# A change to a kernel

A Trainium2 kernel in raw Bass. Each change is traced through the code before it is run; then its result is given, and at the end why.

## The inputs

From the reference program:

~~~python
D_MODEL = 1024
BATCH = 1
SEQ = 512
DEPTH = 2
HEAD_DIM = 64
NSA_HEADS = 8
NSA_KV_GROUPS = 1
NSA_HPG = NSA_HEADS // NSA_KV_GROUPS
SB_HEADS = 4
SB_HEAD_DIM = 128
ROPE_THETA = 500000.0
ROT_DIM = HEAD_DIM // 4
CMP_BLOCK = 32
CMP_STRIDE = 16
CMP_HIDDEN = 256
SEL_BLOCK = 64
SEL_TOP_N = 8
WINDOW = 512
Q_BLOCK = 128
D_FF = 4 * D_MODEL
RMS_EPS = 1e-6
NSA_W = NSA_HEADS * HEAD_DIM
KV_W = NSA_KV_GROUPS * HEAD_DIM
SB_W = SB_HEADS * SB_HEAD_DIM
IN_W = NSA_W + 6 * KV_W + 3 * NSA_HEADS + 3 * SB_W + 2 * D_MODEL
GRID_W = 64
CTX_LEN = 256
N_MIXERS = 2
D_FF_2 = 4 * D_MODEL
N_MOD = 6
NORM_EPS = 1e-6
MLA_HEADS = 8
MLA_NOPE = 128
MLA_ROPE = 64
MLA_V = 128
MLA_Q_RANK = 384
MLA_KV_RANK = 256
ROPE_BASE = 10000.0
GLA_HEADS = 4
GLA_DK = D_MODEL // 2 // GLA_HEADS
GLA_DV = D_MODEL // GLA_HEADS
GLA_GATE_RANK = 16
GLA_TAU = 16.0
GLA_CHUNK = 64
_drawn_inputs = setup_inputs
def setup_inputs(seed=0):
    out = dict(first_inputs(seed))
    for name, value in second_inputs(seed + 1).items():
        if name != "x":
            out[name + "_2"] = value
    return out
def setup_inputs(seed=0):
    import zlib
    import numpy as np
    out = dict(_drawn_inputs(seed))
    spreads = {}
    factors = {'ctx_2': 2.671,
     'norm_g_2': 5.792,
     'mla_g_q_2': 8.0,
     'mla_g_kv_2': 8.0,
     'gla_b_gate_2': 6.349,
     'gla_g_o_2': 8.0}
    for name, (base, spread) in spreads.items():
        noise = np.random.default_rng([zlib.crc32(name.encode()), seed]).standard_normal(out[name].shape)
        drawn = base * np.exp(spread * noise) if base else spread * noise
        out[name] = jnp.asarray(drawn.astype(out[name].dtype))
    for name, factor in factors.items():
        out[name] = (out[name] * factor).astype(out[name].dtype)
    return out
~~~

## The kernel

This version passes the check below. Parts that the changes do not touch are left out, as marked.

~~~python
from contextlib import ExitStack, contextmanager
import numpy as np
import concourse.bass as bass
from concourse import mybir
F32 = mybir.dt.float32
F32R = mybir.dt.float32r
I32 = mybir.dt.int32
U32 = mybir.dt.uint32
ALU = mybir.AluOpType
ACT = mybir.ActivationFunctionType
AX_X = mybir.AxisListType.X
P = 128
# ... lines 13 to 22 left out
HEADS = 8
# ... lines 24 to 36 left out
U_ADA = 24
ADA_PER = U_ADA // (HEADS // 2)
# ... lines 39 to 102 left out
def split_lo(dve, k, n, width=UNIT, it=0, per=0):
    dve.wait_ge(k.w_hi, n + 1 + per * it)
    dve.tensor_tensor(k.wlo[:, n % 2, 0:width], k.raw[:, n % 2, 0:width],
                      k.whi[:, n % 2, 0:width].bitcast(F32), ALU.subtract).then_inc(k.w_lo, 1)
def unit_ready(pe, k, n, it=0, per=0):
# ... lines 108 to 135 left out
    def __init__(self, k, name, src, kt, tok, bank, it=0, sems=None):
        self.k, self.src, self.kt, self.tok, self.bank, self.it = k, src, kt, tok, bank, it
# ... lines 138 to 151 left out
    def act_all(self, act, before=None):
# ... lines 153 to 190 left out
class Normed:
    def __init__(self, k, name, norm, hi, lo, parts):
        self.k, self.norm, self.hi, self.lo, self.parts = k, norm, hi, lo, parts
        self.scaled, self.hi_done, self.lo_done = [k.sem(f"{name}_{s}") for s in ("scaled", "hi_done", "lo_done")]
    def dve(self, dve):
# ... lines 196 to 198 left out
        def lo(t):
            dve.wait_ge(self.hi_done, np_ * (t + 1))
            for c0, w, scale, shift in self.parts:
                src = k.sqt[:, t % 2, c0:c0 + w]
                hi = self.hi[:, t, c0:c0 + w].bitcast(F32)
                dst = self.lo[:, t, c0:c0 + w]
                if shift is None:
                    dve.tensor_tensor(dst, src, hi, ALU.subtract).then_inc(self.lo_done, 1)
                else:
                    dve.scalar_tensor_tensor(dst, src, shift[:, t:t + 1], hi, ALU.add,
                                             ALU.subtract).then_inc(self.lo_done, 1)
        for t in range(kt):
            if t >= 2:
                dve.wait_ge(self.lo_done, np_ * (t - 1))
# ... lines 213 to 216 left out
            if t >= 1:
                lo(t - 1)
        lo(kt - 1)
# ... lines 220 to 227 left out
    def pe_wait(self, pe, t):
        pe.wait_ge(self.lo_done, len(self.parts) * (t + 1))
# ... lines 230 to 437 left out
                last = pe.matmul(k.ps[:, 2048:2048 + NC], b.w2[:, 0, h, :], b.hid[:, 0, h, 0:NC], start=h == 0, stop=h == 1)
            last.then_inc(outs_ready, 1)
            pe.wait_ge(copied, 2)
            for h in range(2):
                last = pe.matmul(k.ps[0:NC, 2560:2560 + 64], b.hid[:, 1, h, 0:NC], b.w2[:, 1, h, 0:64], start=h == 0, stop=h == 1)
            last.then_inc(outs_ready, 1)
        @block.scalar
        def _(act):
            for c in range(2):
                act.wait_ge(hidden, c + 1)
                act.activation(b.hid_row[:, c, :], k.ps[0:NC, c * 512:c * 512 + 256], ACT.Gelu_apprx_tanh).then_inc(gelu, 1)
            for c in range(2):
                act.wait_ge(turned, c + 1)
                src = k.ps[:, 1024 + 512 * c:1024 + 512 * c + 2 * NCP].rearrange("p (h c) -> p h c", c=NCP)
                act.activation(b.hid[:, c, :, 0:NC], src[:, :, 0:NC], ACT.Copy).then_inc(copied, 1)
            act.wait_ge(outs_ready, 1)
            act.activation(b.kc[:, 0:NC], k.ps[:, 2048:2048 + NC], ACT.Copy)
            act.wait_ge(outs_ready, 2)
            act.activation(b.vc[0:NC, :], k.ps[0:NC, 2560:2560 + 64], ACT.Copy)
def stage_cmp_attention(nc, k, b):
    scored, masked, expd, probs, flipped, chain = (
        k.sem(f"ca_{s}") for s in ("scored", "masked", "exp", "probs", "flipped", "chain"))
    with nc.Block() as block:
        @block.tensor
        def _(pe):
            for t in range(QT):
                for h in range(HEADS):
                    r = slice(64 * (h % 2), 64 * (h % 2) + 64)
                    a = t * 512 + 2048 * (h % 2) + h // 2 * NCP
                    last = pe.matmul(k.ps[:, a:a + NC], b.q[r, h // 2, t * P:(t + 1) * P], b.kc[r, 0:NC],
                                     start=True, stop=True)
                last.then_inc(scored, 1)
            for t in range(QT):
                pe.wait_ge(probs, t + 1)
                for h in range(HEADS):
                    a = t * 512 + 2048 * (h // 4) + h % 4 * P
                    last = pe.transpose(k.ps[0:NC, a:a + P], b.pc[:, t, h, 0:NC], k.c["ident"])
                last.then_inc(flipped, 1)
        @block.vector
        def _(dve):
            n = 0
            def link(ins):
                nonlocal n
                n += 1
                ins.then_inc(chain, 1)
                dve.wait_ge(chain, n)
            for t in range(QT):
                s = b.pc[:, t, :, 0:NC]
                neg = k.c["cmpneg"][:, t * NCP:t * NCP + NC].unsqueeze(1).to_broadcast([P, HEADS // 2, NC])
                vis = k.c["cmpvis"][:, t * NCP:t * NCP + NC].unsqueeze(1).to_broadcast([P, HEADS, NC])
                dve.wait_ge(scored, t + 1)
                for odd in range(2):
                    a = t * 512 + 2048 * odd
                    ps = k.ps[:, a:a + HEADS // 2 * NCP].rearrange("p (h c) -> p h c", c=NCP)[:, :, 0:NC]
                    ins = dve.tensor_tensor(b.pc[:, t, odd:HEADS:2, 0:NC], ps, neg, ALU.add)
                    link(ins)
                link(dve.tensor_reduce(b.cst[:, 0, :], s, AX_X, ALU.max))
                dve.tensor_tensor(s, s, b.cst[:, 0, :].unsqueeze(2).to_broadcast([P, HEADS, NC]),
                                  ALU.subtract).then_inc(masked, 1)
                dve.wait_ge(expd, t + 1)
                link(dve.tensor_reduce(b.cst[:, 1, :], s, AX_X, ALU.add))
                link(dve.reciprocal(b.cst[:, 2, :], b.cst[:, 1, :]))
                gate = b.gate[:, t, :].rearrange("p (h c) -> p h c", c=3)[:, :, 0]
                link(dve.tensor_tensor(b.cst[:, 3, :], b.cst[:, 2, :], gate, ALU.mult))
                link(dve.tensor_tensor(s, s, b.cst[:, 3, :].unsqueeze(2).to_broadcast([P, HEADS, NC]), ALU.mult))
                dve.tensor_tensor(s, s, vis, ALU.mult).then_inc(probs, 1)
        @block.scalar
        def _(act):
            def copy(t):
                act.wait_ge(flipped, t + 1)
                for g in range(2):
                    a = t * 512 + 2048 * g
                    act.activation(b.pct[0:NC, 4 * g:4 * g + 4, t * P:(t + 1) * P],
                                   k.ps[0:NC, a:a + 512].rearrange("p (h q) -> p h q", q=P), ACT.Copy)
            for t in range(QT):
                act.wait_ge(masked, t + 1)
                s = b.pc[:, t, :, 0:NC]
                act.activation(s, s, ACT.Exp, scale=HD ** -0.5).then_inc(expd, 1)
                if t:
                    copy(t - 1)
# ... lines 518 to 524 stand in the diff
    LINKS = 4 * U
    ada_loaded = [k.sem(f"sa_ada_loaded{i}") for i in range(3)]
    HALVES = 2 * ADA_PER
    turns = HEADS // 2
    vcols = lambda br: slice(64 * br, 64 * br + 64)
    with nc.Block() as block:
        @block.sync
        def _(sp):
            def load(n, slot):
                sp.dma_start(b.ada_raw[:, slot, :], ada(n)).then_inc(ada_loaded[slot], 16)
            for n in range(3):
                load(n, n)
            with sp.Fori(0, turns - 1) as it:
                for j in range(HALVES):
                    sp.wait_ge(s["ada_used"], HALVES * it + j + 1)
                    load(HALVES * it + j + 3, j % 3)
            for n in range(HALVES * (turns - 1) + 3, HALVES * turns):
                sp.wait_ge(s["ada_used"], n - 2)
                load(n, n % 3)
# ... lines 544 to 553 stand in the diff
                def scores(u):
                    h, t = u // QT, u % QT
                    w = (t + 1) * P
                    r = slice(64 * h, 64 * h + 64)
                    if u == 0:
                        pe.wait_ge(s["staged"], 2 * it + 1)
                    pe.wait_ge(s["expd"], U * it + max(u - 1, 0))
                    for br in range(2):
                        a = (u % 2) * 1024 + br * 512
                        last = pe.matmul(k.ps[:, a:a + w], b.qst[r, t * P:(t + 1) * P], b.kr[r, br, 0:w],
                                         start=True, stop=True)
                    last.then_inc(s["scored"], 1)
                def flips(u):
                    t = u % QT
                    pe.wait_ge(s["scaled"], U * it + u + 1)
                    pe.wait_ge(s["copied_a"], U * it + u)
                    pe.wait_ge(s["copied_v"], U * it + u)
                    for br in range(2):
                        for j in range(t + 1):
                            a = 2048 + br * 512 + j * P
                            last = pe.transpose(k.ps[:, a:a + P], b.p[:, u % 2, br, j * P:(j + 1) * P], k.c["ident"])
                    last.then_inc(s["flipped"], 1)
                def values(u):
                    h, t = u // QT, u % QT
                    rows = slice(64 * h, 64 * h + 64)
                    out = k.ps[rows, 3072 + t * P:3072 + (t + 1) * P]
                    if u == 0:
                        pe.wait_ge(s["lo_done"], it)
                        pe.wait_ge(s["staged"], 2 * it + 2)
                    pe.matmul(out, b.vc[0:NC, :], b.pcst[:, h, t * P:(t + 1) * P], start=True, stop=False)
                    pe.wait_ge(s["copied_a"], U * it + u + 1)
                    pe.wait_ge(s["copied_v"], U * it + u + 1)
                    for br in range(2):
                        for j in range(t + 1):
                            last = pe.matmul(out, b.v[:, j, vcols(br)], b.pt[:, u % 2, br, j * P:(j + 1) * P],
                                             start=False, stop=br == 1 and j == t)
                    last.then_inc(s["summed"], 1)
                def modulation(j):
# ... lines 592 to 598 stand in the diff
                            pe.matmul(out, k.cv_parts[:, kt, :], b.ada_hi[:, n % 2, cols], start=kt == 0, stop=False)
                            last = pe.matmul(out, k.cv_parts[:, kt, :], b.ada_lo[:, n % 3, cols], start=False, stop=kt == KT - 1)
                        last.then_inc(s["ada_used"], 1)
                def turn_rows(j):
                    pe.wait_ge(s["ada_rows"], ADA_PER * it + j + 1)
                    for m in range(2):
                        c = 3840 + 4 * j + 2 * m
                        last = pe.matmul(k.ps[:, c:c + 2], b.ada_row[:, j % 2, m * P:(m + 1) * P], k.c["pairs"][0:4, 0:2],
                                         start=True, stop=True)
                    last.then_inc(s["ada_turned"], 1)
                scores(0)
                scores(1)
                flips(0)
                for u in range(U):
                    if u + 2 < U:
                        scores(u + 2)
                    values(u)
                    if 1 <= u <= ADA_PER:
                        turn_rows(u - 1)
                    if u < ADA_PER:
                        modulation(u)
                    if u + 1 < U:
                        flips(u + 1)
        @block.vector
        def _(dve):
            with dve.Fori(0, HEADS // 2) as it:
                n = 0
                def link(ins):
                    nonlocal n
                    n += 1
                    ins.then_inc(s["chain"], 1)
                    dve.wait_ge(s["chain"], LINKS * it + n)
                def top(u):
                    t = u % QT
                    w = (t + 1) * P
                    dve.wait_ge(s["scored"], U * it + u + 1)
                    a = (u % 2) * 1024
                    both = k.ps[:, a:a + 1024].rearrange("p (b w) -> p b w", b=2)
                    diag = both[:, :, t * P:w]
                    link(dve.tensor_tensor(diag, diag, k.c["causal"].unsqueeze(1).to_broadcast([P, 2, P]), ALU.add))
                    link(dve.tensor_reduce(b.sst[:, u % 2, 0, :], both[:, :, 0:w], AX_X, ALU.max))
                    dve.tensor_scalar(b.sst[:, u % 2, 1, :], b.sst[:, u % 2, 0, :], -(HD ** -0.5), None,
                                      ALU.mult).then_inc(s["maxed"], 1)
                def scale(u):
                    h, t = u // QT, u % QT
                    w = (t + 1) * P
                    dve.wait_ge(s["expd"], U * it + u + 1)
                    link(dve.reciprocal(b.sst[:, u % 2, 3, :], b.sst[:, u % 2, 2, :]))
                    gate = b.gate[:, t, bass.ds(6 * it + 3 * h + 1, 2)]
                    link(dve.tensor_tensor(b.sst[:, u % 2, 4, :], b.sst[:, u % 2, 3, :], gate, ALU.mult))
                    for br in range(2):
                        last = dve.tensor_scalar(b.p[:, u % 2, br, 0:w], b.p[:, u % 2, br, 0:w],
                                                 b.sst[:, u % 2, 4, br:br + 1], None, ALU.mult)
                    last.then_inc(s["scaled"], 1)
                def copy(u):
                    w = (u % QT + 1) * P
                    dve.wait_ge(s["flipped"], U * it + u + 1)
# ... lines 656 to 663 stand in the diff
                    if u + 1 < U:
# ... lines 665 to 670 stand in the diff
                assert n == LINKS
        @block.scalar
        def _(act):
            with act.Fori(0, HEADS // 2) as it:
                def exps(u):
                    w = (u % QT + 1) * P
                    act.wait_ge(s["maxed"], U * it + u + 1)
                    if u >= 2:
                        act.wait_ge(s["flipped"], U * it + u - 1)
                    for br in range(2):
                        a = (u % 2) * 1024 + br * 512
                        last = act.activation(b.p[:, u % 2, br, 0:w], k.ps[:, a:a + w], ACT.Exp,
                                              bias=b.sst[:, u % 2, 1, br:br + 1], scale=HD ** -0.5,
                                              accum_out=b.sst[:, u % 2, 2, br:br + 1])
                    last.then_inc(s["expd"], 1)
                def copy(u):
                    w = (u % QT + 1) * P
                    act.wait_ge(s["flipped"], U * it + u + 1)
                    if u >= 2:
                        act.wait_ge(s["summed"], U * it + u - 1)
                    act.activation(b.pt[:, u % 2, 0, 0:w], k.ps[:, 2048:2048 + w], ACT.Copy).then_inc(s["copied_a"], 1)
                act.wait_ge(s["scored"], U * it)
                act.activation(b.qst, b.qr[:, it, :], ACT.Copy).then_inc(s["staged"], 1)
                act.wait_ge(s["summed"], U * it)
                act.activation(b.pcst, b.pct[0:NC, bass.ds(2 * it, 2), :], ACT.Copy).then_inc(s["staged"], 1)
                exps(0)
                exps(1)
                def rows(j):
                    act.wait_ge(s["ada_used"], HALVES * it + 2 * j + 2)
                    if j >= 2:
                        act.wait_ge(s["ada_turned"], ADA_PER * it + j - 1)
                    act.activation(b.ada_row[:, j % 2, :], k.ps[0:4, 3584:3840], ACT.Copy).then_inc(s["ada_rows"], 1)
                def hi(j):
                    act.wait_ge(ada_loaded[j % 3], 16 * (j // 3 + 1) + 16 * (HALVES // 3) * it)
                    if j >= 2:
                        act.wait_ge(s["ada_used"], HALVES * it + j - 1)
                    act.activation(b.ada_hi[:, j % 2, :], b.ada_raw[:, j % 3, :], ACT.Copy).then_inc(s["ada_hi"], 1)
                hi(0)
                hi(1)
                for u in range(U):
                    copy(u)
                    if u + 2 < U:
                        exps(u + 2)
                    if u < ADA_PER:
                        rows(u)
                        if u + 1 < ADA_PER:
                            hi(2 * u + 2)
                            hi(2 * u + 3)
                act.wait_ge(s["ada_turned"], ADA_PER * (it + 1))
                act.activation(k.mod[:, bass.ds((turns * k.layer + it) * 4 * ADA_PER, 4 * ADA_PER)],
                               k.ps[:, 3840:3840 + 4 * ADA_PER], ACT.Copy).then_inc(s["ada_out"], 1)
                act.wait_ge(s["summed"], U * (it + 1))
                act.activation(b.onhi[:, it, :], k.ps[:, 3072:3584], ACT.Copy).then_inc(s["hi_done"], 1)
def stage_stick_breaking(nc, k, b):
    names = ("zeroed", "staged", "scored", "absd", "expd", "logd", "soft", "totals", "weighed", "weights", "summed", "hi_done",
             "lo_done", "chain")
    s = {n: k.sem(f"sb_{n}") for n in names}
    order = list(range(QT))[::-1]
    TOTALS = QT - 1
    LINKS = QT
    with nc.Block() as block:
        @block.gpsimd
        def _(pool):
            pool.memset(b.tot, 0.0).then_inc(s["zeroed"], 1)
            pool.wait_ge(s["zeroed"], 1)
            with pool.Fori(0, SBH) as it:
                for i, j in enumerate(order[:-1]):
                    pool.wait_ge(s["soft"], QT * it + i + 1)
                    if i:
                        pool.wait_ge(s["totals"], TOTALS * it + i)
                    pool.tensor_tensor(b.tot[:, j, j * P:SEQ], b.sp[:, j, j * P:SEQ], b.tot[:, j + 1, j * P:SEQ],
                                       ALU.add).then_inc(s["totals"], 1)
        @block.tensor
        def _(pe):
            with pe.Fori(0, SBH) as it:
                pe.wait_ge(s["staged"], 2 * it + 2)
                for j in order:
                    pe.matmul(k.ps[:, j * 512:j * 512 + SEQ - j * P], b.kst[:, j * P:(j + 1) * P],
                              b.sbq[:, it, j * P:SEQ], start=True, stop=True).then_inc(s["scored"], 1)
                for i, j in enumerate(order):
# ... lines 751 to 762 left out
                pe.wait_ge(s["lo_done"], it)
# ... lines 764 to 768 left out
        def _(dve):
            with dve.Fori(0, SBH) as it:
                n = 0
                def link(ins):
                    nonlocal n
                    n += 1
                    ins.then_inc(s["chain"], 1)
                    dve.wait_ge(s["chain"], LINKS * it + n)
# ... lines 777 to 783 left out
                dve.tensor_tensor(b.oslo[:, it, :], k.ps[:, 2048:2560], b.oshi[:, it, :].bitcast(F32),
                                  ALU.subtract).then_inc(s["lo_done"], 1)
# ... lines 786 to 809 left out
def stage_merge(nc, k, b, stream, n0):
    names = ("ready", "taken_a", "taken_v", "gates", "part", "mixed", "hi_done", "lo_done")
# ... lines 812 to 814 left out
    with nc.Block() as block:
# ... lines 816 to 871 left out
        def _(dve):
            split_lo(dve, k, n0)
            split_lo(dve, k, n0 + 1)
            def turn(it, last_turn):
                for pr in range(PAIRS):
                    base = PAIRS * it + pr
                    for u in range(3):
                        if u == 2:
# ... lines 880 to 893 left out
                            for m in range(2):
                                dve.wait_ge(s["hi_done"], 2 * base + m + 1)
                                i = 4 * it + 2 * pr + m
                                dve.tensor_tensor(b.mlo[:, i, :], b.mt[:, m, :], b.mhi[:, i, :].bitcast(F32),
                                                  ALU.subtract).then_inc(s["lo_done"], 1)
                            dve.wait_ge(s["lo_done"], 2 * base + 2)
# ... lines 900 to 939 left out
def stage_mlp(nc, k, name, stream, n0, y, hid_hi, hid_lo, tok, post, pre, last_unit):
# ... lines 941 to 949 left out
    with nc.Block() as block:
# ... lines 951 to 1014 left out
        def _(dve):
# ... lines 1016 to 1020 left out
            def group(it, first, last_group):
                for j in range(T1):
# ... lines 1023 to 1026 left out
                    dve.tensor_tensor(hid_lo[:, j, 0:tok], sq, hid_hi[:, j, 0:tok].bitcast(F32),
                                      ALU.subtract).then_inc(s["hid_lo"], 1)
# ... lines 1029 to 1062 left out
def stage_rope_tables(nc, k, b, positions, inv_freq):
    loaded, chain, sined = k.sem("rt_loaded"), k.sem("rt_chain"), k.sem("rt_sin")
# ... lines 1065 to 1068 left out
    with nc.Block() as block:
# ... lines 1070 to 1074 left out
        def _(dve):
            n = 0
            def link(ins):
                nonlocal n
                n += 1
                ins.then_inc(chain, 1)
                dve.wait_ge(chain, n)
# ... lines 1082 to 1174 left out
def stage_norm(nc, k, name, src, kt, hi, lo, scale):
    norm = Norm(k, f"{name}_n", src, kt, TOK, 5)
    normed = Normed(k, f"{name}_h", norm, hi, lo, [(0, TOK, scale, None)])
# ... lines 1178 to 1233 left out
def stage_latent_attention(nc, k, b, stream, n0):
    names = ("projected", "taken_a", "staged", "raw", "turned", "half1", "half2", "rotated", "scored", "maxed",
             "expd", "scaled", "flipped", "copied_a", "copied_v", "summed", "hi_done", "lo_done", "chain")
# ... lines 1237 to 1244 left out
    with nc.Block() as block:
# ... lines 1246 to 1259 left out
        def head(pe, hd, H, it, last_head):
# ... lines 1261 to 1288 left out
            def values(u):
                k0, w = keys(u)
                if u == 0:
                    pe.wait_ge(s["staged"], H + 1)
                    pe.wait_ge(s["lo_done"], H)
# ... lines 1294 to 1331 left out
        def head_v(dve, hd, H, it, last_head):
            n = 0
            def link(ins):
                nonlocal n
                n += 1
                ins.then_inc(s["chain"], 1)
                dve.wait_ge(s["chain"], LINKS * H + n)
# ... lines 1339 to 1370 left out
            dve.tensor_tensor(k.hlo[:, H, :], k.ps[:, 3072:3072 + TOK], k.hhi[:, H, :].bitcast(F32),
                              ALU.subtract).then_inc(s["lo_done"], 1)
# ... lines 1373 to 1429 left out
def stage_gla_heads(nc, k, b, a, stream, n0):
    names = ("small", "zeroed", "projected", "taken_q", "taken_k", "taken_v", "taken_r", "gated", "biased", "absd",
             "exp1", "logd", "ends", "decays", "tilted", "tilted_p", "attended", "masked", "flipped", "turned",
             "state_f", "state_b", "updated_f", "updated_b", "summed", "o_out", "normed", "value", "hi_done",
             "lo_done", "ready", "added", "chain")
# ... lines 1435 to 1450 left out
    with nc.Block() as block:
# ... lines 1452 to 1460 left out
        def _(pe):
            with pe.Fori(0, GH) as it:
# ... lines 1463 to 1468 left out
                pe.wait_ge(s["lo_done"], 2 * it)
# ... lines 1470 to 1539 left out
                for m in range(KT):
                    if m >= 4:
                        pe.wait_ge(s["added"], KT * it + m - 3)
                    last = dense_tile(pe, k, [k.ps[:, (m % 4) * 512:(m % 4) * 512 + 512]],
                                      unit_tiles(k, n0 + 3, 0, 2, 1024, m), b.o_hi, b.o_lo, SEQ,
                                      (lambda i: pe.wait_ge(s["lo_done"], 2 * it + i + 1)) if m == 0 else None)
# ... lines 1546 to 1554 left out
        def turn_v(dve, it, last_turn):
            norm = b.o_norm.at(it)
            n = 0
            def link(ins):
                nonlocal n
                n += 1
                ins.then_inc(s["chain"], 1)
                dve.wait_ge(s["chain"], CHAIN * it + n)
# ... lines 1563 to 1567 left out
            for d in range(2):
                dve.wait_ge(s["logd"], 2 * it + d + 1)
                link(dve.scalar_tensor_tensor(g[d], g[d], 0.0, tail[d], ALU.min, ALU.subtract))
                link(dve.tensor_tensor_scan(cum[d], b.reset, g[d], 0.0, ALU.mult, ALU.add))
                total = chunked(cum[d])[:, :, CH - 1:CH]
                if d == 0:
                    dve.tensor_tensor(chunked(tail[0]), total.to_broadcast([P, NCH, CH]), chunked(cum[0]),
                                      ALU.subtract).then_inc(s["ends"], 1)
                else:
                    link(dve.tensor_tensor(tail[1], cum[1], g[1], ALU.subtract))
                    dve.tensor_tensor(chunked(b.kt[:, 1, :]), total[:, 0:LAT].to_broadcast([P, LAT, CH]),
                                      chunked(tail[1][:, 0:SEQ]), ALU.subtract).then_inc(s["ends"], 1)
# ... lines 1580 to 1612 left out
            for t in range(2):
                dve.wait_ge(s["hi_done"], 2 * it + t + 1)
                dve.tensor_tensor(b.o_lo[:, t, :], b.of[:, t, :], b.o_hi[:, t, :].bitcast(F32),
                                  ALU.subtract).then_inc(s["lo_done"], 1)
# ... lines 1617 to 1798 left out
def first_block(nc, k, a):
# ... lines 1800 to 1821 left out
    b.ada_raw, b.ada_lo = at("ada_raw", [P, 3, UNIT // 2], F32, 121), at("ada_lo", [P, 3, UNIT // 2], F32R, 121)
    b.ada_hi, b.ada_row = at("ada_hi", [P, 2, UNIT // 2], F32R, 133), at("ada_row", [4, 2, 256], F32, 51)
# ... lines 1824 to 1858 left out
def build(nc, a):
    with ExitStack() as es:
# ... lines 1861 to 1897 left out
        with nc.Block() as block:
# ... lines 1899 to 1912 left out
            def _(dve):
                dve.wait_ge(silu, 2)
                dve.tensor_tensor(k.cv_parts[:, :, 2:4], k.cv, k.cv_parts[:, :, 0:2].bitcast(F32), ALU.subtract)
# ... lines 1916 to 1978 left out
~~~

## The check

Each version is built for the chip and then run in the instruction-level simulator with its race detector on. The run must end, and the outputs must be finite and agree with the reference within bounds. A version can fail by a data race, a semaphore race, a deadlock, NaN or inf, wrong values, a read of memory that it has not written, or a refusal by the build. The simulator fills memory that was never written with NaN and refuses most reads of bytes that still belong to an earlier tile.

## Change 1, to the kernel above

~~~diff
--- before.py
+++ after.py
@@ -518,7 +518,7 @@
             copy(QT - 1)
 def stage_causal_attention(nc, k, b, ada):
     names = ("staged", "scored", "maxed", "expd", "scaled", "flipped", "copied_a", "copied_v", "summed", "hi_done",
-             "lo_done", "chain", "ada_hi", "ada_lo", "ada_used", "ada_rows", "ada_turned",
+             "lo_done", "chain", "ada_hi", "ada_lo_v", "ada_lo_p", "ada_used", "ada_rows", "ada_turned",
              "ada_out")
     s = {n: k.sem(f"sa_{n}") for n in names}
     U = 2 * QT
@@ -544,10 +544,10 @@
         @block.gpsimd
         def _(pool):
             with pool.Fori(0, turns) as it:
-                for j in range(HALVES):
+                for j in range(1, HALVES, 2):
                     pool.wait_ge(s["ada_hi"], HALVES * it + j + 1)
                     pool.tensor_tensor(b.ada_lo[:, j % 3, :], b.ada_raw[:, j % 3, :], b.ada_hi[:, j % 2, :].bitcast(F32),
-                                       ALU.subtract).then_inc(s["ada_lo"], 1)
+                                       ALU.subtract).then_inc(s["ada_lo_p"], 1)
         @block.tensor
         def _(pe):
             with pe.Fori(0, HEADS // 2) as it:
@@ -592,7 +592,7 @@
                     if j == 0:
                         pe.wait_ge(s["ada_out"], it)
                     for n in (2 * j, 2 * j + 1):
-                        pe.wait_ge(s["ada_lo"], HALVES * it + n + 1)
+                        pe.wait_ge(s["ada_lo_p" if n % 2 else "ada_lo_v"], ADA_PER * it + j + 1)
                         for i in range(4):
                             kt, cols = 4 * (n % 2) + i, slice(i * 256, (i + 1) * 256)
                             out = k.ps[0:4, 3584:3840]
@@ -656,8 +656,13 @@
                     if u >= 2:
                         dve.wait_ge(s["summed"], U * it + u - 1)
                     dve.tensor_copy(b.pt[:, u % 2, 1, 0:w], k.ps[:, 2560:2560 + w]).then_inc(s["copied_v"], 1)
+                def lo(j):
+                    dve.wait_ge(s["ada_hi"], HALVES * it + j + 1)
+                    dve.tensor_tensor(b.ada_lo[:, j % 3, :], b.ada_raw[:, j % 3, :], b.ada_hi[:, j % 2, :].bitcast(F32),
+                                      ALU.subtract).then_inc(s["ada_lo_v"], 1)
                 top(0)
                 top(1)
+                lo(0)
                 scale(0)
                 for u in range(U):
                     copy(u)
@@ -665,6 +670,8 @@
                         scale(u + 1)
                     if u + 2 < U:
                         top(u + 2)
+                    if u + 1 < ADA_PER:
+                        lo(2 * u + 2)
                 dve.wait_ge(s["hi_done"], it + 1)
                 dve.tensor_tensor(b.onlo[:, it, :], k.ps[:, 3072:3584], b.onhi[:, it, :].bitcast(F32),
                                   ALU.subtract).then_inc(s["lo_done"], 1)
~~~

### Trace

1. The hunks, in order.
- Names: the semaphore `ada_lo` becomes `ada_lo_v` and `ada_lo_p`, one semaphore more in all.
- GpSimd loop: it now runs j = 1, 3, ..., 11, writes `b.ada_lo[:, j % 3, :]`, reads `b.ada_raw` and `b.ada_hi`, and increments `ada_lo_p`.
- TensorE `modulation`: the wait is chosen by the parity of n, with target `ADA_PER * it + j + 1`.
- VectorE: a new `lo(j)` of the same form increments `ada_lo_v`, and `lo(0)` stands after `top(1)`.
- VectorE loop: `lo(2 * u + 2)` runs when `u + 1 < ADA_PER`.

2. Constants. `ADA_PER = 24 // 4 = 6`, `HALVES = 12` and `turns = 4`. SEQ = 512 in blocks of 128 gives QT = 4 and U = 8, which agrees with `LINKS = 4 * U` (two links in `top` and two in `scale`). `lo` does not call `link`, so `assert n == LINKS` still sees 32.

3. Coverage and counts. VectorE runs lo(0), then for u = 0..4 lo(2), 4, 6, 8, 10: six per turn. GpSimd runs 1, 3, 5, 7, 9, 11: six per turn. Together they cover 0..11 once. For turn 0, j = 0: n = 0 waits `ada_lo_v` >= 1 and n = 1 waits `ada_lo_p` >= 1. For turn 1, j = 3: n = 6 waits `ada_lo_v` >= 10, which lo(0), 2, 4, 6 bring from 6 to 10; n = 7 waits `ada_lo_p` >= 10, met by 1, 3, 5, 7. For turn 3, j = 5: both wait 24, the final totals. Each semaphore has a single incrementing engine, so no wait can be met by the other engine's increment.

4. Does any wait still name `ada_lo` as a semaphore? The whole of `stage_causal_attention` is printed between the code and the diff. Its only former users were the GpSimd loop and `modulation`, and both changed. The remaining `b.ada_lo` is the buffer.

5. Can lo(j) read raw data before it is loaded, or hi before it is written? `lo` waits `ada_hi >= HALVES * it + j + 1`. ScalarE's `hi(j)` increments that after waiting `ada_loaded[j % 3]`. ScalarE issues hi(0), hi(1), hi(2), ... in index order, and the Trainium skill describes its queue as strict FIFO with engine-attached increments firing on completion. Count j + 1 therefore means hi(j) has completed, and the DMA that hi(j) waited for has landed. For j = 0 in turn 1 the load target is 16 + 64 = 80, the fifth load of slot 0 (n = 0, 3, 6, 9, 12). This closes for both engines.

6. Can lo(j) overwrite an `ada_lo` slot still being read? With three slots and two parities, the previous writer of a slot is now the other engine: lo(6) on VectorE follows lo(3) on GpSimd in slot 0. `hi(6)` waits `ada_used >= HALVES * it + 5`, meaning n = 4 and everything before it has been used. TensorE completes matmuls in program order, and n = 3 itself waited for lo(3). So lo(3)'s write and its reads precede lo(6). In general `hi(j)` requires n = j - 2, stronger than the needed n = j - 3.

7. What about j = 0 and 1, where `hi` has no `ada_used` wait? At turn 1, slot 0 last held n = 9 and slot 1 last held n = 10. Earlier on the ScalarE queue, `rows(5)` of turn 0 waited `ada_used >= 12`. hi(0) of turn 1 follows it, and lo(0) follows hi(0). Lo(2) in slot 2, after n = 11, waits for hi(2), which requires `ada_used` >= 13.

8. The allocation lines place `ada_raw` and `ada_lo` both with the last argument 121 and the same shape `[P, 3, UNIT // 2]`; `at` itself is left out. If they share bytes, the subtraction is in place over one slot. Is that hazardous on VectorE? Output and first input are then the same addresses, element for element, and a `tensor_tensor` has no 2-port mode, so there is no half-split of the stream. ScalarE's read of raw is finished by the `ada_hi` count. The next DMA into that slot waits `ada_used` for n, and n waited its lo: `sp.wait_ge(s["ada_used"], HALVES * it + j + 1)` precedes load j + 3. The tail loads wait n - 2, for example load 39 waits 37, which is the use of n = 36. The chain through TensorE covers VectorE as well as GpSimd.

9. Can hi be overwritten while lo reads it? `hi(j + 2)` reuses slot j % 2 and waits `ada_used >= HALVES * it + j + 1`, the use of n = j, which waited for lo(j) on its own engine's semaphore. The parity selection keeps this exact. TensorE's read of `ada_hi` is also covered, because lo(n) came after hi(n).

10. Does the new blocking wait on VectorE close a cycle? At the start: top(0) and top(1) issue before lo(0). ScalarE runs exps(0), exps(1), then hi(0); the exps need `maxed`, supplied by those tops. Lo(0) then needs only hi(0), and scale(0) follows. TensorE's flips(0) waits for scale(0), but scores(0) and scores(1) do not. No cycle here.

11. Middle trip, u = 1. VectorE runs copy(1), scale(2), top(3), lo(4). Lo(4) needs hi(4), which ScalarE issues after copy(1), exps(3) and rows(1). Exps(3) needs top(3), already issued. Rows(1) needs `ada_used` >= 4, that is modulation(1). TensorE reaches it after scores(3), values(1) and turn_rows(0). Scores(3) needs `expd` >= 2. Values(1) needs both copies of u = 1, issued earlier on their queues. Turn_rows(0) needs rows(0), already done. Modulation(1) needs lo(2) from VectorE's u = 0 trip and lo(3) from GpSimd. None of these needs VectorE past lo(4). TensorE's flips(2) comes after modulation(1), and scale(2) precedes lo(4).

12. First and last trips of the same pattern. For u = 0, lo(2) waits hi(2), which follows rows(0), hence modulation(0), fed by lo(0) and lo(1). For u = 4, lo(10) waits hi(10), after rows(4) and modulation(4), fed by lo(8) and lo(9). Then TensorE's modulation(5) uses lo(10) and lo(11). No lo is issued at u = 5. Placing lo after `top(u + 2)` is what prevents exps(u + 2) from waiting behind it.

13. Turn boundary. VectorE ends by waiting `hi_done`. ScalarE provides that after `ada_turned` >= 6 and `summed` >= 8. TensorE reaches turn_rows(5) at u = 6 and values(7) at u = 7 with no new lo outstanding. Modulation(0) of the next turn waits `ada_out`, issued before `hi_done`. This closes.

14. Legality. All three operands are SBUF fp32 or a bitcast of it, starting on one partition; `split_lo` subtracts in the same way on VectorE. No PSUM is touched, and the two SBUF inputs share a start quadrant. Port sharing with GpSimd costs time only. The neighbours of lo on VectorE (`maxed`, `chain`, `scaled` and `copied_v` work) do not touch these tiles.

15. One additional semaphore is requested. The helper `k.sem` is left out, so the total cannot be formed, and nothing printed shows exhaustion.

16. Weighing. The riskiest new access is VectorE overwriting a slot last written by GpSimd; it is closed by `act.wait_ge(s["ada_used"], HALVES * it + j - 1)` together with the parity wait in `modulation`. The most plausible hang is closed by the position of lo after `top(u + 2)`. No fault was found, and the forecast is a pass.

Verdict before the run: it passes the check (chance of passing: 94 in 100).

### Result

The version passed the check.

## Why change 1 passed

A near version deadlocked:

~~~text
DeadlockException: Deadlock detected!
simulate(): machine quiescent with 11 timeline(s) still parked — deadlock:
  Core 0: ACT waits for DVE, DVE waits for ACT.
  The program has branches, so an instruction said to be still to come may never run.
  Core 0: ACT is stuck at I-2481 (Activation, kernel.py:689): sa_maxed (Sem147) is 0 and must be >= 1. DVE I-2172 (TensorScalarPtr, kernel.py:640) would add 1, but comes 6 instructions after I-2156, where DVE is stuck; 7 more instructions would add to it.
[cut]
~~~

From that version to this one:

~~~diff
--- before.py
+++ after.py
@@ -661,7 +661,7 @@
                     dve.tensor_tensor(b.ada_lo[:, j % 3, :], b.ada_raw[:, j % 3, :], b.ada_hi[:, j % 2, :].bitcast(F32),
                                       ALU.subtract).then_inc(s["ada_lo_v"], 1)
-                lo(0)
                 top(0)
                 top(1)
+                lo(0)
                 scale(0)
                 for u in range(U):
~~~

The easiest break is the prologue on VectorE. `lo(0)` waits `ada_hi >= 1`, and only ScalarE's `hi(0)` supplies that. ScalarE issues `exps(0)`, `exps(1)`, then `hi(0)`; each `exps(u)` first waits `s["maxed"]`, which only VectorE's `top(u)` increments. So `lo(0)` must follow `top(0)` and `top(1)`, as it does here.

The near version puts `lo(0)` first. Its message has ACT stuck with `sa_maxed` at 0, needing 1, while the DVE instruction that would add 1 (I-2172) comes 6 instructions after I-2156, where DVE is stuck. The message is cut before naming DVE's wait; it is likely the `ada_hi` wait in `lo(0)`, the statement moved ahead of `top(0)`. The 7 further adders fit the eight `top` calls with U = 8. A `lo(0)` between the two tops would leave `exps(1)` unserved in the same way (not run).

The rule comes from the code and from in-order issue: a wait on one queue may not stand before the work that the other queue needs in order to reach the matching increment. In the loop, `lo(2 * u + 2)` after `top(u + 2)` obeys it too. The data side holds because from j = 2 on `hi(j)` waits `ada_used` for n = j - 2, `rows(5)` of the turn before covers j = 0 and 1, and TensorE waits the semaphore of each half's own writer.

On a chip. No chip run of this version is shown, and a pass in the simulator leaves that open.

The trace in hindsight. The forecast was right. Step 10 decided it: it places `top(0)` and `top(1)` before `lo(0)`, exactly the order the near version lacks. Steps 11 and 12 close the loop trips, and their counts recompute.

Step 14 is false in "All three operands are SBUF fp32 or a bitcast of it": the output `b.ada_lo` is allocated F32R, and only the two inputs are read as F32.

Step 16 names the position after `top(u + 2)` as what closes the likeliest hang; the hang that was run is in the prologue, closed by step 10.

Step 8 rested on the left-out `at`, and step 15 on the left-out `k.sem`. The pass settles the doubt about the extra semaphore in the build, and that the checker accepts whatever overlap `at` gives.

To carry over. When work that waits on another engine is moved onto an in-order queue, list what that other engine must finish before its increment, and check that the new wait stands after every instruction on the receiving queue that supplies it, in the prologue as well as in the loop.
